# Network of attention, gated recurrence and squared-ReLU MLPs with Strassen products

A Trainium2 kernel in Tile, and a series of changes to it. Each change is traced through the code, then its result is given.

The kernel records every instruction as an `Op` in a `Schedule`, which orders the ops by predecessors and free buffers before they are issued to the five engines. Activations and weights live in tagged SBUF tiles with fixed slot counts (`a`, `t`, `m`, `wr`, `wh`, `wl`). Large products are split into high and low F32R parts, and each product runs as three matmuls into PSUM tiles of tag `p` or `q`, four slots each. The MLPs use seven-product Strassen forms: `pair` builds hidden rows, some of them through quarter products resumed as generators, and `down` combines the second layer's products. Tile accesses are tracked when instructions are issued, and that tracking supplies the semaphores between engines and DMAs.

## The inputs

The reference program's inputs, by name, type and shape:

~~~text
x: float32 [1, 1024, 1024]
positions: int32 [1, 1024]
mix_norm: float32 [2, 1024]
mlp_norm: float32 [2, 1024]
final_norm: float32 [1024]
attn_w_qkv: float32 [1, 1024, 1536]
attn_b_qkv: float32 [1, 1536]
attn_sinks: float32 [1, 16]
attn_w_o: float32 [1, 1024, 1024]
hgrn_w_in: float32 [1, 1024, 4096]
hgrn_g_norm: float32 [1, 1024]
hgrn_w_o: float32 [1, 1024, 1024]
hgrn_lower_bounds: float32 [2, 1024]
mlp_w_up: float32 [2, 1024, 4096]
mlp_w_down: float32 [2, 4096, 1024]
~~~

## The kernel

This version passes the check below. Parts that the changes do not touch are left out, as marked.

~~~python
import heapq
from contextlib import ExitStack
import numpy as np
import concourse.bass as bass
import concourse.tile as tile
from concourse import mybir
from concourse.masks import make_identity
F32 = mybir.dt.float32
F32R = mybir.dt.float32r
I32 = mybir.dt.int32
AF = mybir.ActivationFunctionType
ALU = mybir.AluOpType
AX = mybir.AxisListType
P = 128
T = 1024
D = 1024
KT = D // P
NH = 2
TH = T // NH
FF = 4096
MT = FF // P
EPS = 1e-5
N_PAR = 8 * KT
NHQ = 16
NG = 4
HD = 64
ROT = 16
NBLK = T // P
BPH = NBLK // NH
NEG = -1e30
INV_FREQ = [float(v) for v in np.float32(500000.0) ** (-np.arange(0, ROT, 2, dtype=np.float32) / np.float32(ROT))]
MAGIC = 12582912.0
TWO_PI = (6.28125, 2029.0 / 2**20, 2 * np.pi - 6.28125 - 2029.0 / 2**20)
PI_DOWN = float(np.float32(3.1415925))
BUFS = {"a": 60, "t": 18, "m": 6, "sm": 8, "wr": 6, "wh": 5, "wl": 5, "p": 4, "q": 4}
CH = 64
LEVELS = 6
HOMES = "aaaaaaaaaaaa"
K_SPANS = ((-1, 3), (2, 6), (5, 8))
class View:
    def __init__(self, buf, steps=(), part=None):
        self.buf, self.steps, self.part = buf, steps, part
    def _then(self, *step):
        return View(self.buf, self.steps + (step,), self.part)
    def only(self, *parts):
        return View(self.buf, self.steps, parts)
    def __getitem__(self, key):
        return self._then("__getitem__", (key,), {})
    def bitcast(self, dt):
        return self._then("bitcast", (dt,), {})
    def unsqueeze(self, axis):
        return self._then("unsqueeze", (axis,), {})
    def to_broadcast(self, shape):
        return self._then("to_broadcast", (shape,), {})
    def rearrange(self, pattern, **kw):
        return self._then("rearrange", (pattern,), kw)
# ... lines 57 to 61 left out
class Buf:
    def __init__(self, pool, bufs, shape, dtype, tag, name):
        self.pool, self.bufs, self.shape, self.dtype, self.tag, self.name = pool, bufs, shape, dtype, tag, name
        self.tile = None
        self.writer, self.readers = {}, {}
        self.uses, self.users = 0, []
        self.freed, self.previous, self.read = 0.0, None, {}
    def keys(self, part):
        return set(self.writer) | set(self.readers) if part is None else {*part, None}
# ... lines 71 to 85 left out
    def handle(self):
        if self.tile is None:
            tag = f"{self.tag}_{self.slot}"
            self.tile = self.pool.tile(self.shape, self.dtype, tag=tag, name=self.name, bufs=1)
        return self.tile
def place(v):
    return v.place() if isinstance(v, View) else v
class Op:
    __slots__ = ("ways", "tail", "bufs", "first", "before", "after", "banks", "table", "rank", "form", "index",
                 "wait", "ready", "engine", "begin", "end", "late", "then")
ENGINES = ("SP", "PE", "ACT", "DVE", "Pool")
LATENCY = {
# ... lines 98 to 103 left out
WEIGH = 1.0
DRAIN = {"whole": 200.0, "columns": 200.0}
LOAD, STORE = 3000.0, 2000.0
HALF = {"ACT": 125.0, "DVE": 105.0}
READERS = {"ACT": "DVE", "DVE": "ACT"}
TABLES = {AF.Sqrt: "sqrt", AF.Sin: "sin", AF.Exp: "exp", AF.Tanh: "exp"}
WAIT = 0.5
FIRST = {"SP": 700.0, "PE": 850.0, "ACT": 700.0, "DVE": 800.0, "Pool": 800.0}
TABLE, REUSE, PASSES = 1283.0, 200.0, 4
FULL = {512: 227.3, 256: 119.8}
LEAD = 100
BEHIND = 120
WARM = 11
ROWS = 16
EVACUATE = 100
HK = KT // 2
INNER = 2, 4
FIRSTS = 2, 2
ORDER, AHEAD, HELD = (1, 5, 2, 6, 3, 7, 4), 2, (3, 7, 4)
class Schedule:
    def __init__(self):
        self.ops, self.tags, self.lead = [], {}, 0
    def tile(self, pool, bufs, shape, dtype, tag, name):
        return View(Buf(pool, bufs, shape, dtype, tag, name))
    def add(self, ways, outs, ins, tail=0.0, form=None, table=None):
        op = Op()
        op.ways, op.tail, op.form, op.table, op.index = ways, tail, form, table, len(self.ops)
        lead = self.lead
        if any(isinstance(v, View) and v.buf.tag == "p" for v in ins):
            lead = max(lead, EVACUATE)
        op.late = None
        op.rank, op.after, op.first = (len(self.ops) - lead, len(self.ops)), [], []
        before, bufs = set(), {}
        for views, writes in ((ins, False), (outs, True)):
# ... lines 138 to 157 left out
    def forward(self):
# ... lines 159 to 177 left out
        for op in self.ops:
            op.wait, op.ready, op.engine = len(op.before) + len(op.bufs), 0.0, None
        for op in self.ops:
            if op.wait == 0:
# ... lines 182 to 185 left out
        def better_elsewhere(op, e, t):
            waiting = sum(o.ways[e][1] for _, o in ready[e] if not o.engine and len(o.ways) == 1)
            for other, (_, cost) in op.ways.items():
                if other != e:
                    ahead = sum(o.ways[other][1] for r, o in ready.get(other, ()) if r < op.rank and not o.engine)
                    if max(t, free_at.get(other, 0.0)) + ahead + cost < t + op.ways[e][1] + WEIGH * waiting:
                        return True
            return False
# ... lines 194 to 285 left out
        def push(op):
            heapq.heappush(heaps[op.engine], (-op.late, -place[op], op))
# ... lines 288 to 325 left out
class Net:
    def __init__(self, ctx, tc, io):
        self.nc, self.io = tc.nc, io
        self.s = Schedule()
        self.n = 0
        self.x = None
        self.pool = ctx.enter_context(tc.tile_pool(name="sb", bufs=1))
        self.pp = ctx.enter_context(tc.tile_pool(name="ps", bufs=1, space=bass.MemoryType.PSUM))
        self.dram = ctx.enter_context(tc.tile_pool(name="dr", bufs=1, space=bass.MemoryType.DRAM))
        nc = self.nc
        self.par = self.const((P, N_PAR))
        self.ones = self.const((P, P))
        self.memset(self.ones, 1.0)
        self.mean = self.const((P, 1))
        self.memset(self.mean, 1.0 / D)
        self.eps = self.const((P, 1))
        self.memset(self.eps, EPS)
        zero = self.t(F32, (P, P))
        self.memset(zero, 0.0)
        self.warm(zero)
        self.ident = self.const((P, P))
        self.square = [self.const((P, BPH)) for _ in range(NH)]
        self.op("Pool", nc.gpsimd.affine_select, [self.ident], [zero], 300,
                self.ident, zero, [[-1, P]], ALU.not_equal, 1.0, base=0, channel_multiplier=1)
    def warm(self, zero, n=WARM, tag="p", cost=430.0):
        ps = self.psum(tag)
        for _ in range(n):
            self.op("PE", self.nc.tensor.matmul, [ps], [zero], cost, ps[:, :P], zero, zero, start=True, stop=True, form="whole")
    def tile(self, tag, bufs, shape, dt, pool=None):
        self.n += 1
        return self.s.tile(pool or self.pool, bufs, list(shape), dt, tag, f"{tag}{self.n}")
    def const(self, shape, dt=F32):
        return self.tile(f"c{self.n}", 1, shape, dt)
    def a(self, dt=F32, shape=(P, TH)):
        return self.tile("a", BUFS["a"], shape, dt)
    def t(self, dt=F32, shape=(P, TH), tag="t"):
        return self.tile(tag, BUFS[tag], shape, dt)
    def psum(self, tag="p"):
        return self.tile(tag, BUFS[tag], (P, TH), F32, self.pp)
    def op(self, engine, fn, outs, ins, cost, *args, tail=0.0, form=None, table=None, **kw):
        self.s.add({engine: self.call(fn, *args, **kw) + (cost,)}, outs, ins, tail, form, table)
    def call(self, fn, *args, **kw):
        def issue():
            fn(*[place(a) for a in args], **{k: place(v) for k, v in kw.items()})
        return (issue,)
    def keep(self, v):
        d = self.tile(f"d{self.n}", 1, (P, TH), F32, self.dram)
        self.dma(d, v, 4 * P * TH)
        return d
    def dma(self, out, in_, nbytes):
        self.op("SP", self.nc.sync.dma_start, [out], [in_], max(450.0, nbytes / 320.0), out, in_, tail=LOAD if isinstance(out, View) and out.buf.tag[0] != "d" else STORE)
    def memset(self, out, value, e="DVE", late=()):
        self.op(e, self.engine(e).memset, [out], list(late), 300, out, value)
    def engine(self, e):
        return self.nc.gpsimd if e == "Pool" else self.nc.vector
    def act(self, out, in_, func, n=TH, bias=None, scale=1.0, accum=None, more=0.0):
        kw, cost = {}, (52 if in_.buf.tag in "pq" else 94) + n * 0.834 + more
        if bias is not None:
            kw["bias"] = bias
            cost += 95
        if not isinstance(scale, float):
            cost += 95
        if accum is not None:
            kw["accum_out"] = accum
            cost += 95
        self.op("ACT", self.nc.scalar.activation, [out] + [accum] * (accum is not None), [in_, bias, scale], cost,
                out, in_, func, scale=scale, table=TABLES.get(func), **kw)
    def copy(self, out, in_, n=TH, engines=("ACT",), psum=True, more=0.0):
        ways = {"ACT": self.call(self.nc.scalar.copy, out, in_) + ((52 if psum else 94) + n * 0.834 + more,)}
        ways["DVE"] = self.call(self.nc.vector.tensor_copy, out, in_) + (70 + n * (1.04 if psum else 0.52),)
        self.s.add({e: ways[e] for e in engines}, [out], [in_])
    def tt(self, e, out, x, y, alu, n=TH, more=0.0):
        cost = {"DVE": 70 + n * 1.04 + more, "Pool": 147 + n * 2.105}
        engines = ("DVE",) if e == "any" else (e,)
        ways = {e: self.call(self.engine(e).tensor_tensor, out, x, y, alu) + (cost[e],) for e in engines}
        self.s.add(ways, [out], [x, y])
    def stt(self, out, x, scalar, y, op0, op1, n=TH, more=0.0):
        self.op("DVE", self.nc.vector.scalar_tensor_tensor, [out], [x, scalar, y], 70 + n * 1.04 + more + 60 * isinstance(scalar, View),
                out, x, scalar, y, op0, op1)
    def ts(self, e, out, x, s1, s2, op0, op1=None, n=TH, psum=False):
# ... lines 406 to 408 left out
        self.op(e, self.engine(e).tensor_scalar, [out], [x, s1, s2], cost, out, x, s1, s2, op0, *rest)
    def mm(self, out, lhsT, rhs, start, stop, n=TH, rate=1.0, form="whole", late=(), **kw):
        cost = FULL.get(n, n / 2.25 + 4) if rate == 1.0 else n * rate / 2.4 + 4
        self.op("PE", self.nc.tensor.matmul, [out], [lhsT, rhs, *late], cost, out, lhsT, rhs, start=start, stop=stop, form=form, **kw)
    def mm3(self, out, w, x, start, stop, n=TH, **kw):
        (wh, wl), (xh, xl) = w, x
        self.mm(out, wh, xh, start, False, n, **kw)
        self.mm(out, wh, xl, False, False, n, **kw)
        self.mm(out, wl, xh, False, stop, n, **kw)
    def transpose(self, out, in_):
        self.op("PE", self.nc.tensor.transpose, [out], [in_, self.ident], 109, out, in_, self.ident, form="whole")
    def gain(self, which, kt):
        return self.par[:, which * KT + kt : which * KT + kt + 1]
    def raw(self, src):
        r = self.tile("wr", BUFS["wr"], (P, TH), F32)
        self.dma(r, src, 4 * P * TH)
        return r
    def weight_split(self, z, first=0, engines=("ACT",)):
        hi, lo = (self.tile(tag, BUFS[tag], (P, TH), F32R) for tag in ("wh", "wl"))
        c, n = slice(first, TH), TH - first
        self.copy(hi[:, c], z[:, c], n, engines, False)
        self.tt("any", lo[:, c], z[:, c], hi[:, c].bitcast(F32), ALU.subtract, n)
        return hi, lo
    def weight(self, src):
        self.s.lead = LEAD
        w = [self.weight_split(self.raw(src[:, c : c + TH])) for c in (0, TH)]
        self.s.lead = 0
        return w
    def blocks(self, w):
        return [(hi[:, c : c + P], lo[:, c : c + P]) for hi, lo in w for c in range(0, TH, P)]
    def split(self, src, new=None):
        hi, lo = ((new or self.a)(F32R) for _ in range(2))
        self.copy(hi, src, TH, psum=False)
        self.tt("any", lo, src, hi.bitcast(F32), ALU.subtract)
        return hi, lo
    def load_x(self, halves=range(NH)):
        self.x = self.x or [[None] * NH for _ in range(KT)]
        for hf in halves:
            for kt in range(KT):
                self.x[kt][hf] = self.a()
                self.dma(self.x[kt][hf], self.io["x"][hf, kt], 4 * P * TH)
    def sum_squares(self, tiles, n=TH):
        acc = None
        for x in tiles:
            sq = self.t()[:, :n]
            self.act(sq, x, AF.Square, n)
            if acc is not None:
                self.tt("any", acc, acc, sq, ALU.add, n)
            acc = sq if acc is None else acc
        return acc
    def token_rstd(self, acc, inner=1.0, outer=1.0, n=TH, keep=False, more=(), busy=(0, 0)):
        ps = self.psum("q")
        nb = n // P
        parts = [acc, *more]
        for i, z in enumerate(parts):
            for j in range(nb):
                first, last = (j == 0, j == nb - 1) if more else (True, True)
                self.mm(ps[:, j : j + 1], z[:, j * P : j * P + P], self.mean, i == 0 and first, i == len(parts) - 1 and last, P, 2,
                        skip_group_check=bool(more))
            if busy[i > 0]:
                self.warm(self.ident, busy[i > 0], "q", 217.0)
        v, y, z = (self.t(F32, (P, BPH), "sm")[:, :nb] for _ in range(3))
        self.ts("DVE", v, ps[:, :nb], inner, EPS, ALU.mult, ALU.add, 4)
        self.act(y, v, AF.Sqrt, 4)
        self.op("DVE", self.nc.vector.reciprocal, [y], [y], 100, y, y)
        self.tt("DVE", z, y, y, ALU.mult, 4)
        self.stt(z, v, -0.5 * outer, z, ALU.mult, ALU.mult, 4)
        if keep:
            y, r = self.const((P, BPH)), y
        else:
            r = y
        self.stt(y, z, 1.5 * outer, r, ALU.add, ALU.mult, 4)
        return y
    def lay_out(self):
        for v in (self.par, self.ones, self.ident, self.prev_mask, self.mean, self.eps, self.neg, *self.square[:1]):
            v.buf.handle()
        for tag in ("a", "t", "wr", "wh", "wl"):
            for k in range(BUFS[tag]):
                self.pool.tile([P, TH], F32, tag=f"{tag}_{k}", name=f"{tag}_first{k}", bufs=1)
    def spread(self, y, n=TH, r=None):
        own, r = r is None, (r or self.psum("q"))[:, :n]
        more = {} if own else {"skip_group_check": True}
        for j in range(n // P):
            self.mm(r[:, j * P : j * P + P], y[:, j : j + 1].to_broadcast([P, P]), self.ident, own or j == 0, True, P, 4, **more)
        return r
    def rstd(self, acc, inner=1.0, outer=1.0, n=TH):
        return self.spread(self.token_rstd(acc, inner, outer, n), n)
    def scaled(self, which, hf):
        h = []
        for kt in range(KT):
            x, gain = self.x[kt][hf], self.gain(which, kt)
            hi, lo = self.a(F32R), self.a(F32R)
            self.act(hi, x, AF.Copy, scale=gain)
            self.stt(lo, x, gain, hi.bitcast(F32), ALU.mult, ALU.subtract)
            h.append((hi, lo))
        total = self.sum_squares([self.x[kt][hf] for kt in range(KT)])
        self.s.lead = 0 if hf else -BEHIND
        r = self.token_rstd(total)
        self.s.lead = 0
        return h, r
    def square_relu(self, m, hf, c, psum):
        r = c
        if psum:
            r = self.t()
            self.act(r, c, AF.Relu)
            self.stt(r, c, 0.0, r, ALU.max, ALU.mult)
        else:
            on_dve = self.call(self.nc.vector.scalar_tensor_tensor, c, c, 0.0, c, ALU.max, ALU.mult)[0]
            steps = [self.call(self.nc.scalar.activation, c, c, func)[0] for func in (AF.Relu, AF.Square)]
            def on_act():
                for step in steps:
                    step()
            self.s.add({"ACT": (on_act, 2 * (94 + TH * 0.834) + 150), "DVE": (on_dve, 70 + TH * 1.04)}, [c], [c])
        self.hid[m, hf] = self.keep(r)
# ... lines 523 to 526 left out
    def weigh(self, hf):
        y = self.token_rstd(self.sum_squares([self.x[kt][hf] for kt in range(KT)]))
        self.tt("DVE", self.square[hf], y, y, ALU.mult, 4)
        self.spill(hf)
# ... lines 531 to 537 left out
    def finish(self, which, upper_first=False, keep=False):
# ... lines 539 to 571 left out
        return x
    def mlp_first(self, layer):
        self.layer, self.hid, self.y = layer, {}, {}
        yield from self.begin(2 + layer)
        if not layer:
            self.weigh(0)
    def mlp_second(self):
        self.first = [self.pair_first(m) for m in range(FIRSTS[self.layer])]
        x = self.finish(2 + self.layer, keep=True)
        if not self.layer:
            self.weigh(1)
        return x
    def product(self, ps, w, x, start, n=TH):
        more = {} if start else {"skip_group_check": True}
        for j in range(HK):
            c = slice(j * P, j * P + P)
            self.mm3(ps, (w[0][:, c], w[1][:, c]), x[j], start and j == 0, j == HK - 1, n, **more)
    def strassen_weights(self, first, second, done=(), inner=()):
        self.s.lead = LEAD
        a = {(i, k): self.raw(src[:, k * TH : k * TH + TH]) for i, src in enumerate((first, second)) for k in range(2)}
        s1, s2, s3, s4 = (self.t(tag="m") for _ in range(4))
        self.tt("any", s1, a[1, 0], a[1, 1], ALU.add)
        self.tt("any", s2, s1, a[0, 0], ALU.subtract)
        self.tt("any", s3, a[0, 0], a[1, 0], ALU.subtract)
        self.tt("any", s4, a[0, 1], s2, ALU.subtract)
        order = [(1, a[0, 0]), (5, s1), (2, a[0, 1]), (6, s2), (3, s4), (7, s3), (4, a[1, 1])]
        order = [(name, z) for name, z in order if name not in done]
        own = {2: a[0, 1], 3: s4}
        for leaf, rows, names, places in inner:
            if rows:
                up, low = (z if isinstance(z, View) else own[z] if isinstance(z, int) else self.raw(z) for z in rows)
                upper, lower = self.t(tag="m"), self.t(tag="m")
                L, R = slice(0, 2 * P), slice(2 * P, TH)
                self.tt("any", upper[:, L], low[:, L], low[:, R], ALU.add, 2 * P)
                self.tt("any", upper[:, R], upper[:, L], up[:, L], ALU.subtract, 2 * P)
                self.tt("any", lower[:, L], up[:, L], low[:, L], ALU.subtract, 2 * P)
                self.tt("any", lower[:, R], up[:, R], upper[:, R], ALU.subtract, 2 * P)
                self.rows[leaf] = {"12": up, "56": upper, "73": lower, "4": low}
            for name, place in zip(names, places):
                order.insert(place, ((leaf, name), self.rows[leaf][name]))
        self.fourth = s4
        w = {name: self.weight_split(z, 2 * P * (isinstance(name, tuple) and name[1] == "4")) for name, z in order}
        self.s.lead = 0
        return w
    def inner_operands(self, own, kept, homes):
        u = []
        for j in range(HK):
            z = self.t()
            self.dma(z, kept[j], 4 * P * TH)
            u.append(z)
        L, R = slice(0, 2 * P), slice(2 * P, TH)
        part = lambda x, c, k: tuple(z[:, c].only(k) for z in x)
        x, t = {1: [part(own[j], L, "L") for j in range(2)]}, [self.t() for _ in range(2)]
        x[2], x[3] = ([tuple(z[:, c] for z in own[j]) for j in range(2, HK)] for c in (L, R))
        new = lambda dt: self.t(dt, tag=next(homes))
        def split(name, z):
            y = self.split(z, new if homes else self.t)
            x[name] = [tuple(v[:, c] for v in y) for c in (L, R)] if homes else self.put_by(y)
        def each(z, f):
            for j, c in enumerate((L, R)):
                f(z[:, c], j)
        each(t[0], lambda z, j: self.tt("any", z, u[j][:, R], u[j][:, L], ALU.subtract, 2 * P))
        if not homes:
            for name, parts in list(x.items()):
                x[name] = [self.tile(f"d{self.n}", 1, (P, TH), F32, self.dram) for _ in range(2)]
                for d, halves in zip(x[name], zip(*parts)):
                    for c, z in zip((L, R), halves):
                        self.dma(d[:, c].only(c.start), z.bitcast(F32), 4 * P * 2 * P)
            split(5, t[0])
        else:
            x[5] = []
        for j, c in enumerate((L, R) if homes else ()):
            hi, lo = part(own[j], R, "R")
            self.copy(hi, t[0][:, c], 2 * P, psum=False)
            self.tt("any", lo, t[0][:, c], hi.bitcast(F32), ALU.subtract, 2 * P)
            x[5].append((hi, lo))
        each(t[0], lambda z, j: self.tt("any", z, u[j + 2][:, R], z, ALU.subtract, 2 * P))
        split(6, t[0])
        each(t[0], lambda z, j: self.tt("any", z, u[j + 2][:, L], z, ALU.subtract, 2 * P))
        split(4, t[0])
        each(t[1], lambda z, j: self.tt("any", z, u[j + 2][:, R], u[j][:, R], ALU.subtract, 2 * P))
        split(7, t[1])
        return x
    def inner_products(self, leaf, w, x, sums, steps):
        main, side = (self.psum()[:, : 2 * P] for _ in range(2))
        L, R = slice(0, 2 * P), slice(2 * P, TH)
# ... lines 658 to 660 left out
        for step in steps:
            for name in step:
                ps, tile, first, start, (i, c) = of[name]
                y = x[name]
                if len(y) == 2 and isinstance(y[0], View):
# ... lines 666 to 668 left out
                    y = [tuple(z[:, k] for z in got) for k in (L, R)]
                more = {} if start else {"skip_group_check": True}
                for j in range(2):
                    k = slice(first + j * P, first + j * P + P)
# ... lines 673 to 677 left out
                w, more = more, (yield)
    def pair_first(self, m):
        self.s.lead = LEAD
        up = self.io["up"][self.layer, m]
        w = [self.weight_split(self.raw(up[:, c : c + TH])) for c in (0, TH)]
        self.s.lead = 0
        main, own, u1 = self.psum("q"), self.psum(), self.t()
        self.product(main, w[0], self.b[1], True)
        self.copy(u1, main)
        self.product(own, w[1], self.b[2], True)
        self.tt("DVE", u1, own, u1, ALU.add)
        self.square_relu(m, 0, u1, False)
        return main
    def pair(self, m, x, leaves):
        up, half = self.io["up"][self.layer], MT // 2
        last, odd = m == half - 1, m % 2
        inner, four = [], ("12", "56", "73", "4")
        if leaves and odd and m >= FIRSTS[self.layer]:
            inner.append((2, (up[m - 1][:, TH:], 2), four, (1, 3, 5, 7)))
        if leaves and odd:
            inner.append((3, (self.fourth, 3), four if last else four[:2], (6, 9, 10, 11)))
            if last:
                inner.append((4, (up[m - 1 + half][:, TH:], up[m + half][:, TH:]), four, (9, 11, 13, 15)))
        elif leaves and m > INNER[self.layer] + 1:
            inner.append((4, (up[m - 2 + half][:, TH:], up[m - 1 + half][:, TH:]), four, (1, 3, 5, 7)))
            inner.append((3, (), four[2:], (2, 5)))
        w = self.strassen_weights(up[m], up[m + half], ((1, 2) if m < FIRSTS[self.layer] else ()) + ((2, 3, 4) if leaves else ()), inner)
        def read(ps):
            z = self.t()
            self.copy(z, ps)
            return z
        def leaf(i, steps):
            return self.inner_products(i, w, self.quarters[i], [z for _, z in self.sums[i][-2:]], steps)
        def between(k):
            for z in now[k]:
                next(z)
        begun = m < FIRSTS[self.layer]
        main = self.first[m] if begun else self.psum("q")
        side = self.psum() if m < FIRSTS[self.layer] - 2 else self.psum("q")
        now = [()] * 4
        if leaves:
            if not begun:
                self.product(main, w[1], x[1], True)
                u1 = read(main)
                self.sums[2].append((m, u1))
            if odd and not begun:
                z2 = leaf(2, ((1, 2), (6, 5), (7, 3), (4,)))
                now = [[z2], [z2], [z2], [z2]]
            elif m > INNER[self.layer] + 1:
                z4, z3 = leaf(4, ((1, 2), (6, 5), (7, 3), (4,))), self.rest
                z3.send(w)
                now = [[z4, z3], [z4, z3], [z4], [z4]]
        elif not begun:
            own = self.psum()
            self.product(main, w[1], x[1], True)
            u1 = read(main)
            self.product(own, w[2], x[2], True)
            self.tt("DVE", u1, own, u1, ALU.add)
            self.square_relu(m, 0, u1, False)
        between(0)
        self.product(side, w[5], x[5], True)
        p5 = read(side)
        between(1)
        self.product(main, w[6], x[6], False)
        u2 = read(main)
        if leaves:
            self.tt("DVE", u2, u2, p5, ALU.add)
            self.sums[3].append((m, u2))
# ... lines 746 to 748 left out
        else:
            self.product(side, w[3], x[3], False)
            self.tt("DVE", u2, side, u2, ALU.add)
            self.square_relu(m, 1, u2, False)
        between(2)
        if leaves and last:
# ... lines 755 to 761 left out
        else:
            u3 = read(main)
        between(3)
        if leaves and odd:
            next(z3)
        self.tt("any", p5, p5, u3, ALU.add)
        self.square_relu(m + half, 1, p5, False)
        if not leaves:
            self.product(main, w[4], x[4], False)
            self.square_relu(m + half, 0, main, True)
            return
        if odd and not begun:
            for n, u in self.sums[2][-2:]:
                self.square_relu(n, 0, u, False)
        elif m > INNER[self.layer] + 1:
            for n, u in self.sums[3][-3:-1]:
                self.square_relu(n, 1, u, False)
            for n, u in self.sums[4][-2:]:
                self.square_relu(n, 0, u, False)
        self.sums[4].append((m + half, u3))
        if last:
            next(z4)
            next(z3)
            next(z4)
            next(z3)
            for n, u in self.sums[3][-2:]:
                self.square_relu(n, 1, u, False)
            for n, u in self.sums[4][-2:]:
                self.square_relu(n, 0, u, False)
    def mlp(self, cut):
        x = self.mlp_second()
        for m in range(MT // 2):
            if m == INNER[self.layer]:
                homes = iter(HOMES)
                self.quarters = {2: self.inner_operands(self.b[2], self.u[HK:], homes),
                                 3: self.inner_operands(self.b[3], self.u3, None),
                                 4: self.inner_operands(self.b[4], self.u4, homes)}
                self.sums, self.rows = {2: [], 3: [], 4: []}, {}
            self.pair(m, x, m >= INNER[self.layer])
            if self.layer and m == 1:
                self.weigh(0)
                self.weigh(1)
        yield from self.down(cut)
    def hidden(self, i, hf, p):
        z = self.t()
        self.dma(z, self.hid[p + i * MT // 2, hf], 4 * P * TH)
        return z
    def operands(self, name, p, T, S, held=False):
        a = lambda i, k: self.raw(self.io["down"][self.layer, k, p, :, i])
        h = lambda i, hf: self.hidden(i, hf, p)
        def sum_of(tile, x, y, alu=ALU.subtract):
# ... lines 813 to 833 left out
        else:
            w, x = S[p], h(1, 1)
        got = self.split(w) if held else self.weight_split(w), self.split(x)
        if name == 5:
            S[p] = sum_of(self.a(), w, first)
        return got
    def down(self, cut):
        n, ahead = MT // 2, 2
        T, S, y = {}, {}, {}
        main = [self.psum("q") for _ in range(HK)]
        side = [self.psum() for m in range(HK)]
        def products(names, ps, ws, start, stop, tokens=slice(0, TH), ms=range(HK)):
            for p in ps:
                for name in names:
                    (wh, wl), (xh, xl) = ws[name, p]
                    for m in ms:
                        out = (main if name in (1, 6, 7, 4) else side)[m][:, tokens]
                        c = slice(m * P, m * P + P)
                        more = {"skip_group_check": True} if name in (6, 7, 4, 2, 3) or not start else {}
                        first = p == 0 and not more
                        self.mm3(out, (wh[:, c], wl[:, c]), (xh[:, tokens], xl[:, tokens]), first, p == stop,
                                 tokens.stop - tokens.start, **more)
        def run_pass(names, held=0, kept=()):
            ws, todo = {}, list(range(n))
            for p in range(n):
                while todo and todo[0] <= p + ahead or (todo and todo[0] >= n - held and p >= n - held - 1):
                    q = todo.pop(0)
                    for name in names:
                        ws[name, q] = self.operands(name, q, T, S, q >= n - held or (name, q) in kept)
                if p < n - held:
                    products([name for name in names if (name, p) not in kept], [p], ws, True, n - held - 1)
            return ws
        def scaled_sum(hf, out, z, tokens=slice(0, TH)):
            k = tokens.stop - tokens.start
            u = self.t(tag="m")[:, :k]
            self.tt("DVE", u, z, self.r[hf][:, tokens], ALU.mult, k)
            part = out[:, tokens].only(tokens.start)
            self.tt("any", part, u, part, ALU.add, k)
        def residual(m, hf):
            z = self.a()
            self.dma(z, self.x[m][hf], 4 * P * TH)
            return z
# ... lines 876 to 889 left out
            self.copy(self.r[hf], self.spread(self.square[hf], r=side[hf]))
        for m in range(HK):
            self.tt("DVE", y[0, 1, m], y[0, 1, m], y[1, 1, m], ALU.add)
        run_pass((7,))
        parts = [self.t() for _ in range(HK)]
        for m in range(HK):
            self.copy(parts[m], main[m])
        for m in range(HK):
            self.tt("DVE", y[1, 1, m], parts[m], y[1, 1, m], ALU.add)
        for m in range(HK):
            z = residual(m + HK, 1)
            scaled_sum(1, z, y[1, 1, m])
            self.x[m + HK][1] = z
        for m in range(HK):
            self.copy(side[m], y[0, 0, m], psum=False)
        run_pass((2,))
        for m in range(HK):
            z = residual(m, 0)
            scaled_sum(0, z, side[m])
            self.x[m][0] = z
        for m in range(HK):
            self.copy(side[m], y[0, 1, m], psum=False)
            self.x[m][1] = residual(m, 1)
        run_pass((4,))
        for m in range(HK):
            z = residual(m + HK, 0)
            scaled_sum(0, z, main[m])
            self.x[m + HK][0] = z
        if not cut:
            held = 4
            ws = run_pass((3,), held)
            yield 0, slice(0, TH)
            for m in range(HK):
                products((3,), range(n - held, n), ws, False, n - 1, ms=[m])
                scaled_sum(1, self.x[m][1], side[m])
            yield 1, slice(0, TH)
            return
        held = n // 2
        ws = run_pass((3,), held)
        yield 0, slice(0, TH)
        for c in (0, TH // 2):
# ... lines 931 to 987 left out
    def k_tiles(self, i):
        if self.ks[i] is None:
# ... lines 990 to 992 left out
            for g, z in enumerate(self.kl[i]):
                _, o = self.rows(g)
                self.memset(z[o].bitcast(F32).only("o"), 0.0, "Pool", late)
            if K_SPANS[i][0] < 0:
                for z in self.ks[i] + self.kl[i]:
                    self.memset(z[:, :P].bitcast(F32).only(-1), 0.0, "Pool", late)
        return self.ks[i], self.kl[i]
    def rows(self, g):
        lo, hi = slice(0, HD), slice(HD, P)
        return (hi, lo) if g % 2 else (lo, hi)
    def first_loads(self):
        ahead = []
        self.s.lead = LEAD
        self.x = [[None] * NH for _ in range(KT)]
        rows = self.t()
        self.op("ACT", self.nc.scalar.dma_start, [rows], [self.io["par"]], 100, rows[:ROWS], self.io["par"], tail=2900.0)
        ps = self.psum()
        n = N_PAR // ROWS
        for k in range(n):
            self.op("PE", self.nc.tensor.transpose, [ps], [rows, self.ident], 109, ps[:, k * ROWS : k * ROWS + ROWS],
                    rows[:ROWS, k * P : k * P + P], self.ident[:ROWS, :ROWS], form="whole")
        self.copy(self.par, ps[:, :N_PAR], N_PAR)
        for kt in range(KT):
            self.x[kt][0] = self.a()
            self.dma(self.x[kt][0], self.io["x"][0, kt], 4 * P * TH)
            if kt < BUFS["wr"]:
                c = kt % 2 * TH
                ahead.append(self.raw(self.io["wqkv"][0, kt // 2][:, c : c + TH]))
        self.s.lead = 0
        return ahead
    def qkv(self, hf, h, r, ahead=()):
        blocks = range(hf * BPH, hf * BPH + BPH)
        for cg in range(3):
            ps = {n: self.psum() for n in blocks}
            for kt in range(KT):
                self.s.lead = LEAD
                c = kt % 2 * TH
                known = cg == 0 and kt < len(ahead)
                raw = ahead[kt] if known else self.raw(self.io["wqkv"][cg, kt // 2][:, c : c + TH])
                w = self.weight_split(raw, engines=("ACT",) if kt or cg or hf else ("DVE",))
                self.s.lead = 0
                hh, hl = h[kt]
                for n in blocks:
                    tok = slice((n % BPH) * P, (n % BPH) * P + P)
                    self.mm3(ps[n], (hh[:, tok], hl[:, tok]), w, kt == 0, kt == KT - 1)
                    if kt == KT - 1:
                        self.projected(cg, n, ps[n], r[:, n % BPH : n % BPH + 1])
                yield
    def projected(self, cg, n, ps, r):
        if cg == 0:
            self.keys_values(n, ps, r)
        else:
            q = self.a()
            self.stt(q, ps, r, self.bias[cg], ALU.mult, ALU.add)
            self.rope(q, 8, n)
            self.q[n][cg - 1] = q
    def keys_values(self, n, ps, r):
        W = NG * HD
# ... lines 1051 to 1076 left out
    def attend(self, hf, out):
        blocks = range(hf * BPH, hf * BPH + BPH)
        for gp in range(NG // 2):
# ... lines 1080 to 1091 left out
            for e in range(2):
# ... lines 1093 to 1095 left out
                for n in blocks[::4]:
# ... lines 1097 to 1100 left out
                    self.values(g, n, parts, out)
    def values(self, g, n, parts, out):
        both = [y for block in parts for y, v in block]
        po = [self.psum("q").rearrange("p (h s) -> p h s", h=2) for _ in range(2)]
# ... lines 1105 to 1152 left out
    def o_proj(self, hf, out):
        a = [self.split(out[g, j]) for g in range(NG) for j in range(2)]
        for m in range(KT):
# ... lines 1156 to 1163 left out
            yield
    def attention(self, layer):
        self.v, self.dv, self.ks, self.kl = [], [], [None] * 3, [None] * 3
        self.q = [[None] * 2 for _ in range(NBLK)]
# ... lines 1168 to 1210 left out
    def put_by(self, views):
        return [self.keep(v.bitcast(F32)) for v in views]
    def take_back(self, kept):
        views = [self.a(F32R) for _ in kept]
        for v, k in zip(views, kept):
            self.dma(v.bitcast(F32), k, 4 * P * TH)
        return views
    def two_first(self, which, e, x):
# ... lines 1219 to 1226 left out
        return main, y0
    def two(self, which, e, x, out, begun=None):
        w = self.strassen_weights(*(self.io["win"][i, e] for i in which), (1, 2) if begun else ())
        main, y0 = begun or (self.psum(), self.t())
# ... lines 1231 to 1255 left out
        yield
    def gates(self, e, x, rs, r, out, begun):
        y = []
        yield from self.two((0, 3), e, x, y, begun[0])
# ... lines 1260 to 1284 left out
    def recurrence(self, e, gates, totals, out):
        nc = self.nc
        NC = NH * BPH
# ... lines 1288 to 1293 left out
        def level(lg, part, qs, ks, late):
            H = 1 << lg
# ... lines 1296 to 1300 left out
        def merge(lg, part):
            H = 1 << lg
# ... lines 1303 to 1307 left out
        def part_of(bank, i):
            return bank[:, i * TH // 2 : (i + 1) * TH // 2].rearrange("p (c t) -> p c t", c=NC)
# ... lines 1310 to 1359 left out
        for hf, (q, k) in enumerate(zip(qs, ks)):
# ... lines 1361 to 1396 left out
            yield
    def back(self, kept):
        z = self.t()
        self.dma(z, kept, 4 * P * TH)
# ... lines 1401 to 1418 left out
    def out_operands(self, e, hf, g, x):
# ... lines 1420 to 1430 left out
        else:
# ... lines 1432 to 1438 left out
            put(3, g)
    def out_weight(self, name, p, kept):
        a = lambda i, k: self.io["wg"][k, p, :, i]
        self.s.lead = LEAD
# ... lines 1443 to 1463 left out
    def hgrn_out(self, x, totals):
# ... lines 1465 to 1471 left out
        def products(name, bank, start, apart=False):
            todo = order.index((name, 0))
            for p in range(HK):
                for q in order[: todo + p + 1 + AHEAD]:
                    if q not in ready:
                        ready[q] = operand(*q)
            got = [ready[name, p] for p in range(HK)]
            turns = [(p, m) for p in range(HK) for m in range(HK)]
            more = {} if start else {"skip_group_check": True}
            for p, m in sorted(turns, key=lambda k: k[1]) if apart else turns:
                c, (w, z) = slice(m * P, m * P + P), got[p]
                self.mm3(bank[m], (w[0][:, c], w[1][:, c]), z, start and p == 0, p == HK - 1, **more)
        def scaled_sum(hf, m, z):
            u, out = self.t(tag="m"), self.a()
            self.tt("DVE", u, z, r[hf], ALU.mult)
            self.dma(out, self.x[m][hf], 4 * P * TH)
            self.tt("any", out, u, out, ALU.add)
            self.x[m][hf] = out
        for hf in range(NH):
            self.copy(r[hf], self.rstd(totals[hf], 0.25, 0.25))
        main, side = [self.psum() for _ in range(HK)], [self.psum("q") for _ in range(HK)]
        p1, p5 = ([self.a() for _ in range(HK)] for _ in range(2))
        products(1, main, True)
        for m in range(HK):
            self.copy(p1[m], main[m])
        products(5, main, False)
        for m in range(HK):
            w, z = ready[2, 0]
            self.mm(side[m], w[0][:, :P], z[0], True, True)
            self.copy(side[m], p1[m], psum=False)
            self.tt("DVE", p5[m], main[m], p1[m], ALU.subtract)
        products(2, side, False)
        for m in range(HK):
            scaled_sum(0, m, side[m])
        yield
        products(6, main, False)
        for m in range(HK):
            self.copy(side[m], main[m])
        products(3, side, False)
        for m in range(HK):
            scaled_sum(1, m, side[m])
        products(7, main, False)
        for m in range(HK):
            self.tt("DVE", side[m], main[m], p5[m], ALU.subtract)
            scaled_sum(1, m + HK, main[m])
        products(4, side, False)
        for m in range(HK):
            scaled_sum(0, m + HK, side[m])
        yield
    def spill(self, hf):
        for kt in range(KT):
            self.x[kt][hf] = self.keep(self.x[kt][hf])
    def hgrn_first(self, layer):
        run(self.begin(layer))
        self.rs = [self.token_rstd(self.sum_squares([self.x[kt][0] for kt in range(KT)]), keep=True)]
        self.spill(0)
    def hgrn(self, layer):
        self.hgrn_constants()
        x, r = self.finish(layer, True), [self.a() for _ in range(NH)]
# ... lines 1531 to 1615 left out
def build(arrays, phases):
    import concourse.bacc as bacc
    nc = bacc.Bacc("TRN2", target_bir_lowering=False, num_devices=1)
    io = {
        k: nc.dram_tensor(f"in_{k}", a.shape, mybir.dt.from_np(a.dtype), kind="ExternalInput").ap()
        for k, a in arrays.items()
    }
    io["out"] = nc.dram_tensor("out", (NH, KT, P, TH), F32, kind="ExternalOutput").ap()
# ... lines 1624 to 1645 left out
~~~

## The check

Each version is built for the chip and then run in the instruction-level simulator with its race detector on. The run must end, and the outputs must be finite and agree with the reference within bounds. A version can fail by a data race (a PSUM bank conflict among them), a semaphore race, a deadlock, NaN or inf, wrong values, a read of memory that it has not written, or a refusal by the build. The simulator fills memory that was never written with NaN and refuses most reads of bytes that still belong to an earlier tile. Tile gives a tile its slot at its first write; tiles of one tag take their slots in the order in which the code first writes them, while other ready work may be reordered; a deadlock over slots is found when the kernel is built.

## Change 1, to the kernel above

~~~diff
--- before.py
+++ after.py
@@ -773,7 +773,7 @@
         if odd and not begun:
             for n, u in self.sums[2][-2:]:
                 self.square_relu(n, 0, u, False)
-        elif m > INNER[self.layer] + 1:
+        elif m > 3:
             for n, u in self.sums[3][-3:-1]:
                 self.square_relu(n, 1, u, False)
             for n, u in self.sums[4][-2:]:
@@ -791,13 +791,13 @@
     def mlp(self, cut):
         x = self.mlp_second()
         for m in range(MT // 2):
-            if m == INNER[self.layer]:
+            if m == 2:
                 homes = iter(HOMES)
                 self.quarters = {2: self.inner_operands(self.b[2], self.u[HK:], homes),
                                  3: self.inner_operands(self.b[3], self.u3, None),
                                  4: self.inner_operands(self.b[4], self.u4, homes)}
                 self.sums, self.rows = {2: [], 3: [], 4: []}, {}
-            self.pair(m, x, m >= INNER[self.layer])
+            self.pair(m, x, m > 1)
             if self.layer and m == 1:
                 self.weigh(0)
                 self.weigh(1)
~~~

The change replaces `INNER[self.layer]` with fixed numbers in `mlp` and in the last `square_relu` guard of `pair`, so both layers build `self.quarters` at the third pair. Two things are to be checked: whether `m > 3` agrees with the guards in `pair` that still read `INNER[self.layer] + 1`, in both layers, and whether `inner_operands` finds its slots and intact `self.b` at that pair.

`INNER = 2, 4`, so in layer 1 the two `pair` guards reading `m > INNER[self.layer] + 1` need `m > 5`, while `mlp` starts the quarters at pair 2. In layer 0 all of them still mean `m > 3`. Layer 1's pair 4 is even, so `inner` stays empty: `up[m - 2 + half][:, TH:]`, rows 18 and 19 for leaf 4, and leaf 3's `four[2:]` are never queued. `z4` is not made and `z3.send(w)` is skipped. The edited `elif m > 3` is taken all the same. `self.sums[3][-3:-1]` holds pairs 2 and 3, `self.sums[4][-2:]` holds 18 and 19, and `square_relu` stores all four unfinished. Pair 6 takes 20 and 21, and name 4 is in `done`, so nothing supplies the missing products.

`inner_operands` overwrites right columns of `self.b` tiles. Pairs 0 and 1 make their full products earlier in the code, and with `leaves` true `pair` makes no full product 2, 3 or 4. Both `weigh` calls spill sixteen `a` tiles before the twelve `HOMES` are asked for, so this place holds. `down` then reads wrong `self.hid` rows.

Verdict: it gives wrong values.

Result: the version gave wrong values.

~~~text
output 0 (1, 1024, 1024): relative error 3.277e-01 (under 2e-2 is asked for); farthest at (0, 903, 505): -20.039718627929688 for 6.535732269287109
~~~

## Change 2, to the kernel above

~~~diff
--- before.py
+++ after.py
@@ -486,10 +486,9 @@
             for k in range(BUFS[tag]):
                 self.pool.tile([P, TH], F32, tag=f"{tag}_{k}", name=f"{tag}_first{k}", bufs=1)
     def spread(self, y, n=TH, r=None):
-        own, r = r is None, (r or self.psum("q"))[:, :n]
-        more = {} if own else {"skip_group_check": True}
+        r = (r or self.psum("q"))[:, :n]
         for j in range(n // P):
-            self.mm(r[:, j * P : j * P + P], y[:, j : j + 1].to_broadcast([P, P]), self.ident, own or j == 0, True, P, 4, **more)
+            self.mm(r[:, j * P : j * P + P], y[:, j : j + 1].to_broadcast([P, P]), self.ident, True, True, P, 4)
         return r
     def rstd(self, acc, inner=1.0, outer=1.0, n=TH):
         return self.spread(self.token_rstd(acc, inner, outer, n), n)
@@ -849,7 +848,7 @@
                     for m in ms:
                         out = (main if name in (1, 6, 7, 4) else side)[m][:, tokens]
                         c = slice(m * P, m * P + P)
-                        more = {"skip_group_check": True} if name in (6, 7, 4, 2, 3) or not start else {}
+                        more = {"skip_group_check": True} if name in (6, 7, 4) or not start else {}
                         first = p == 0 and not more
                         self.mm3(out, (wh[:, c], wl[:, c]), (xh[:, tokens], xl[:, tokens]), first, p == stop,
                                  tokens.stop - tokens.start, **more)
@@ -896,20 +895,20 @@
             self.copy(parts[m], main[m])
         for m in range(HK):
             self.tt("DVE", y[1, 1, m], parts[m], y[1, 1, m], ALU.add)
+        for i in range(2):
+            for m in range(HK):
+                z = residual(m + (1 - i) * HK, 1)
+                scaled_sum(1, z, y[1 - i, 1, m])
+                self.x[m + (1 - i) * HK][1] = z
+        run_pass((2,))
+        parts = [self.t() for _ in range(HK)]
         for m in range(HK):
-            z = residual(m + HK, 1)
-            scaled_sum(1, z, y[1, 1, m])
-            self.x[m + HK][1] = z
+            self.copy(parts[m], side[m])
         for m in range(HK):
-            self.copy(side[m], y[0, 0, m], psum=False)
-        run_pass((2,))
-        for m in range(HK):
+            self.tt("DVE", y[0, 0, m], parts[m], y[0, 0, m], ALU.add)
             z = residual(m, 0)
-            scaled_sum(0, z, side[m])
+            scaled_sum(0, z, y[0, 0, m])
             self.x[m][0] = z
-        for m in range(HK):
-            self.copy(side[m], y[0, 1, m], psum=False)
-            self.x[m][1] = residual(m, 1)
         run_pass((4,))
         for m in range(HK):
             z = residual(m + HK, 0)
~~~

The change starts the name 2 and 3 products of `down` afresh in `side`, adds `y[0, 0, m]` and `y[0, 1, m]` outside PSUM, and starts every `spread` block. Two things are to be checked: whether each of those terms and the held products enters its sum exactly once, and whether updates of `self.x[m][1]` under differing `only(tokens.start)` keys give the right sum in any permitted order.

With `start` true, names 2 and 3 now get `more = {}`, so `first` holds at `p == 0`. That 512-column matmul clears the bank's written-bits and overwrites `side[m]`; later `p` add. For name 2, `parts[m]` takes the finished product and one `tt` adds it to `y[0, 0, m]`, which feeds one `scaled_sum`. Name 3's held products come at `p` above 0, so `first` is false and they add onto its earlier `p`. `y[1, 1, m]` enters at `i == 0` and `y[0, 1, m]` at `i == 1`; the old copies into `side` are gone, so each term counts once. In `spread` the four 128-column blocks are disjoint, and a start clears bits, not data, so all four survive.

`residual` loads the whole tile, and `keys` returns `{*part, None}`, so an update under any key follows that load. The new update carries key 0; a slice starting at `TH // 2` carries 256 and may be placed before it. Each is one `part = u + part`, and "any" resolves to DVE. Where these DVE updates overlap, they get waits when issued. Base plus both scaled terms is the sum in either order.

Verdict: it passes the check.

Result: the version passed the check.

## Change 3, to the kernel above

~~~diff
--- before.py
+++ after.py
@@ -1005,7 +1005,7 @@
         self.s.lead = LEAD
         self.x = [[None] * NH for _ in range(KT)]
         rows = self.t()
-        self.op("ACT", self.nc.scalar.dma_start, [rows], [self.io["par"]], 100, rows[:ROWS], self.io["par"], tail=2900.0)
+        self.op("ACT", self.nc.scalar.dma_start, [rows], [self.io["par"]], 100, rows[:ROWS], self.io["par"], tail=1800.0)
         ps = self.psum()
         n = N_PAR // ROWS
         for k in range(n):
@@ -1028,8 +1028,7 @@
                 self.s.lead = LEAD
                 c = kt % 2 * TH
                 known = cg == 0 and kt < len(ahead)
-                raw = ahead[kt] if known else self.raw(self.io["wqkv"][cg, kt // 2][:, c : c + TH])
-                w = self.weight_split(raw, engines=("ACT",) if kt or cg or hf else ("DVE",))
+                w = self.weight_split(ahead[kt] if known else self.raw(self.io["wqkv"][cg, kt // 2][:, c : c + TH]))
                 self.s.lead = 0
                 hh, hl = h[kt]
                 for n in blocks:
@@ -1496,8 +1495,6 @@
             self.copy(p1[m], main[m])
         products(5, main, False)
         for m in range(HK):
-            w, z = ready[2, 0]
-            self.mm(side[m], w[0][:, :P], z[0], True, True)
             self.copy(side[m], p1[m], psum=False)
             self.tt("DVE", p5[m], main[m], p1[m], ALU.subtract)
         products(2, side, False)
~~~

The change lowers the `par` load's modelled `tail`, always copies the high part of the first `wqkv` weight on ACT, and drops the matmul into `side[m]` before `p1[m]` is copied there. Two things are to be checked: whether the transposes of `rows` wait for its load whatever `tail` says, and whether every column of `side[m]` has its written-bits set when `products(2, side, False)` begins.

The `par` load lists `rows` as its output, and the four transposes list `rows` as an input. `tail` is not passed to the instruction; `add` stores it in `op.tail` for the schedule. The wait in the built kernel comes from tracked accesses to the tile, so the transposes hold until the load lands. The first weight's copy changes engine but writes the same tile in the same code order. This place holds.

Tag `q` has four slots, and the four `side[m]` are live together, so they take all four banks. The last `q` tile recorded before them is `spread`'s for `hf` 1. There `own` is true, so each 128-column block starts anew, and the last leaves only columns 384–511 marked. `self.copy(side[m], p1[m], psum=False)` is an ACT write; the Trainium skill ("PSUM — Partial Sum Buffer") states that such writes neither set nor clear written-bits. With the 512-column matmul gone, nothing marks columns 0–383 in that bank.

`products(2, side, False)` never starts a group, so its first matmul overwrites those columns and `p1[m]` is lost there. `scaled_sum(0, m, side[m])` then carries the short sum onward.

Verdict: it gives wrong values.

Result: the version gave wrong values.

~~~text
output 0 (1, 1024, 1024): relative error 2.790e-01 (under 2e-2 is asked for); farthest at (0, 133, 86): 16.380090713500977 for -8.405688285827637
~~~

## Change 4, on top of change 2

~~~diff
--- before.py
+++ after.py
@@ -112,13 +112,11 @@
 TABLE, REUSE, PASSES = 1283.0, 200.0, 4
 FULL = {512: 227.3, 256: 119.8}
 LEAD = 100
-BEHIND = 120
-WARM = 11
+WARM = 10
 ROWS = 16
 EVACUATE = 100
 HK = KT // 2
-INNER = 2, 4
-FIRSTS = 2, 2
+FIRSTS = 2, 4
 ORDER, AHEAD, HELD = (1, 5, 2, 6, 3, 7, 4), 2, (3, 7, 4)
 class Schedule:
     def __init__(self):
@@ -423,10 +421,10 @@
         r = self.tile("wr", BUFS["wr"], (P, TH), F32)
         self.dma(r, src, 4 * P * TH)
         return r
-    def weight_split(self, z, first=0, engines=("ACT",)):
+    def weight_split(self, z, first=0):
         hi, lo = (self.tile(tag, BUFS[tag], (P, TH), F32R) for tag in ("wh", "wl"))
         c, n = slice(first, TH), TH - first
-        self.copy(hi[:, c], z[:, c], n, engines, False)
+        self.copy(hi[:, c], z[:, c], n, psum=False)
         self.tt("any", lo[:, c], z[:, c], hi[:, c].bitcast(F32), ALU.subtract, n)
         return hi, lo
     def weight(self, src):
@@ -500,11 +498,7 @@
             self.act(hi, x, AF.Copy, scale=gain)
             self.stt(lo, x, gain, hi.bitcast(F32), ALU.mult, ALU.subtract)
             h.append((hi, lo))
-        total = self.sum_squares([self.x[kt][hf] for kt in range(KT)])
-        self.s.lead = 0 if hf else -BEHIND
-        r = self.token_rstd(total)
-        self.s.lead = 0
-        return h, r
+        return h, self.token_rstd(self.sum_squares([self.x[kt][hf] for kt in range(KT)]))
     def square_relu(self, m, hf, c, psum):
         r = c
         if psum:
@@ -683,6 +677,10 @@
         main, own, u1 = self.psum("q"), self.psum(), self.t()
         self.product(main, w[0], self.b[1], True)
         self.copy(u1, main)
+        if m > 1:
+            kept = self.a()
+            self.copy(kept, main)
+            main = kept
         self.product(own, w[1], self.b[2], True)
         self.tt("DVE", u1, own, u1, ALU.add)
         self.square_relu(m, 0, u1, False)
@@ -697,7 +695,7 @@
             inner.append((3, (self.fourth, 3), four if last else four[:2], (6, 9, 10, 11)))
             if last:
                 inner.append((4, (up[m - 1 + half][:, TH:], up[m + half][:, TH:]), four, (9, 11, 13, 15)))
-        elif leaves and m > INNER[self.layer] + 1:
+        elif leaves and m > 3:
             inner.append((4, (up[m - 2 + half][:, TH:], up[m - 1 + half][:, TH:]), four, (1, 3, 5, 7)))
             inner.append((3, (), four[2:], (2, 5)))
         w = self.strassen_weights(up[m], up[m + half], ((1, 2) if m < FIRSTS[self.layer] else ()) + ((2, 3, 4) if leaves else ()), inner)
@@ -711,28 +709,22 @@
             for z in now[k]:
                 next(z)
         begun = m < FIRSTS[self.layer]
-        main = self.first[m] if begun else self.psum("q")
-        side = self.psum() if m < FIRSTS[self.layer] - 2 else self.psum("q")
+        main, side = self.psum("q") if leaves else self.first[m], self.psum("q")
         now = [()] * 4
         if leaves:
-            if not begun:
+            if begun:
+                self.copy(main, self.first[m], psum=False)
+            else:
                 self.product(main, w[1], x[1], True)
                 u1 = read(main)
                 self.sums[2].append((m, u1))
             if odd and not begun:
                 z2 = leaf(2, ((1, 2), (6, 5), (7, 3), (4,)))
                 now = [[z2], [z2], [z2], [z2]]
-            elif m > INNER[self.layer] + 1:
+            elif m > 3:
                 z4, z3 = leaf(4, ((1, 2), (6, 5), (7, 3), (4,))), self.rest
                 z3.send(w)
                 now = [[z4, z3], [z4, z3], [z4], [z4]]
-        elif not begun:
-            own = self.psum()
-            self.product(main, w[1], x[1], True)
-            u1 = read(main)
-            self.product(own, w[2], x[2], True)
-            self.tt("DVE", u1, own, u1, ALU.add)
-            self.square_relu(m, 0, u1, False)
         between(0)
         self.product(side, w[5], x[5], True)
         p5 = read(side)
@@ -772,7 +764,7 @@
         if odd and not begun:
             for n, u in self.sums[2][-2:]:
                 self.square_relu(n, 0, u, False)
-        elif m > INNER[self.layer] + 1:
+        elif m > 3:
             for n, u in self.sums[3][-3:-1]:
                 self.square_relu(n, 1, u, False)
             for n, u in self.sums[4][-2:]:
@@ -790,13 +782,13 @@
     def mlp(self, cut):
         x = self.mlp_second()
         for m in range(MT // 2):
-            if m == INNER[self.layer]:
+            if m == 2:
                 homes = iter(HOMES)
                 self.quarters = {2: self.inner_operands(self.b[2], self.u[HK:], homes),
                                  3: self.inner_operands(self.b[3], self.u3, None),
                                  4: self.inner_operands(self.b[4], self.u4, homes)}
                 self.sums, self.rows = {2: [], 3: [], 4: []}, {}
-            self.pair(m, x, m >= INNER[self.layer])
+            self.pair(m, x, m > 1)
             if self.layer and m == 1:
                 self.weigh(0)
                 self.weigh(1)
@@ -1004,7 +996,7 @@
         self.s.lead = LEAD
         self.x = [[None] * NH for _ in range(KT)]
         rows = self.t()
-        self.op("ACT", self.nc.scalar.dma_start, [rows], [self.io["par"]], 100, rows[:ROWS], self.io["par"], tail=2900.0)
+        self.op("ACT", self.nc.scalar.dma_start, [rows], [self.io["par"]], 100, rows[:ROWS], self.io["par"], tail=1800.0)
         ps = self.psum()
         n = N_PAR // ROWS
         for k in range(n):
@@ -1027,8 +1019,7 @@
                 self.s.lead = LEAD
                 c = kt % 2 * TH
                 known = cg == 0 and kt < len(ahead)
-                raw = ahead[kt] if known else self.raw(self.io["wqkv"][cg, kt // 2][:, c : c + TH])
-                w = self.weight_split(raw, engines=("ACT",) if kt or cg or hf else ("DVE",))
+                w = self.weight_split(ahead[kt] if known else self.raw(self.io["wqkv"][cg, kt // 2][:, c : c + TH]))
                 self.s.lead = 0
                 hh, hl = h[kt]
                 for n in blocks:
@@ -1495,8 +1486,6 @@
             self.copy(p1[m], main[m])
         products(5, main, False)
         for m in range(HK):
-            w, z = ready[2, 0]
-            self.mm(side[m], w[0][:, :P], z[0], True, True)
             self.copy(side[m], p1[m], psum=False)
             self.tt("DVE", p5[m], main[m], p1[m], ALU.subtract)
         products(2, side, False)
~~~

The change begins four layer-1 pairs early, parks two partial products in `a` tiles, fixes the quarter start at the third pair, and removes `hgrn_out`'s matmul into `side[m]`. Two things are to be checked: whether written-bits cover all of `main` when `w[6]` accumulates onto the copied `self.first[m]`, and whether they cover all of `side[m]` when `products(2, side, False)` accumulates onto `p1[m]`.

In layer 1, pairs 2 and 3 are both `begun` and `leaves`, so `main` is a fresh `q` tile filled by `self.copy(main, self.first[m], psum=False)`. That ACT write sets no written-bit, and the next write is `self.product(main, w[6], x[6], False)`. Coverage is what the drawn bank kept: 512 columns after a `main` or `side` product, one column after `token_rstd` in `weigh`. Which bank is drawn does not decide the outcome, because the second place breaks for every choice of slots.

In `hgrn_out` the four `side[m]` are live together and occupy all four `q` banks. The `q` tile recorded just before them is the one `spread` fills for `hf` 1. Every block there has start True, and each start clears the whole bank's bits, so only columns 384–511 stay marked. The copy of `p1[m]` marks nothing, as the Trainium skill ("PSUM — Partial Sum Buffer") states for ScalarE writes.

The removed `self.mm(side[m], w[0][:, :P], z[0], True, True)` had marked all 512 columns. Now the first matmul of `products(2, side, False)` overwrites columns 0–383 in that bank, and `p1[m]` drops out of `scaled_sum` there.

Verdict: it gives wrong values.

Result: the version gave wrong values.

~~~text
output 0 (1, 1024, 1024): relative error 2.790e-01 (under 2e-2 is asked for); farthest at (0, 133, 86): 16.380094528198242 for -8.405688285827637
~~~

## Change 5, on top of change 2

~~~diff
--- before.py
+++ after.py
@@ -1004,7 +1004,7 @@
         self.s.lead = LEAD
         self.x = [[None] * NH for _ in range(KT)]
         rows = self.t()
-        self.op("ACT", self.nc.scalar.dma_start, [rows], [self.io["par"]], 100, rows[:ROWS], self.io["par"], tail=2900.0)
+        self.op("ACT", self.nc.scalar.dma_start, [rows], [self.io["par"]], 100, rows[:ROWS], self.io["par"], tail=1800.0)
         ps = self.psum()
         n = N_PAR // ROWS
         for k in range(n):
@@ -1027,8 +1027,7 @@
                 self.s.lead = LEAD
                 c = kt % 2 * TH
                 known = cg == 0 and kt < len(ahead)
-                raw = ahead[kt] if known else self.raw(self.io["wqkv"][cg, kt // 2][:, c : c + TH])
-                w = self.weight_split(raw, engines=("ACT",) if kt or cg or hf else ("DVE",))
+                w = self.weight_split(ahead[kt] if known else self.raw(self.io["wqkv"][cg, kt // 2][:, c : c + TH]))
                 self.s.lead = 0
                 hh, hl = h[kt]
                 for n in blocks:
~~~

The change lowers the modelled `tail` of the `par` load from 2900 to 1800 and always copies the first `wqkv` weight's high part on ACT. Two things are to be checked: whether the transposes reading `rows` are held until the load has landed independently of `tail`, and whether the resulting order of first writes to the `wr`, `wh` and `wl` tiles leaves no cyclic wait over slots.

The ACT-issued load writes `rows[:ROWS]`, sixteen partitions, and the four transposes read `rows[:ROWS, k * P : k * P + P]`. `rows` is in the load's outputs and in the transposes' inputs, so the schedule places them after it. `op` hands `tail` to `add` and not to `call`, so it can shift only the schedule. The wait PE executes comes from tracking that tile, and by the Trainium skill ("DMA: Bandwidth & Descriptors") the full count of 16 means all data landed. With 1800 the transposes can stand earlier in PE's queue; they still wait for that count, and the load waits on none of them.

`first_loads` makes six raw tiles for the six `wr` slots, and `weight_split` still makes one `wh` and one `wl` per `kt`, in the same order. Only the engine of the first `hi` copy changes. That copy needs the first raw load and a `wh` slot; the subtraction after it stays on DVE. The sixth `wh` needs a release by PE's `kt` 0 products, whose `h` was recorded earlier. `op.wait` counts `len(op.before) + len(op.bufs)`, so an op becomes ready only with its predecessors and buffers settled. No later weight's slot is needed by an earlier weight's copy, so no circle closes.

Verdict: it passes the check.

Result: the version passed the check.
